# A change to a kernel

A Trainium2 kernel in raw Bass. Each change is traced through the code before it is run; then its result is given, and at the end why.

## The inputs

From the reference program:

~~~python
D_MODEL = 1024
BATCH = 1
SEQ = 256
DEPTH = 2
DEC_BATCH = 8
DEC_SEQ = 1
PAST_LEN = 2048
PAGE_SIZE = 128
N_EVEN = (DEPTH + 1) // 2
N_ODD = DEPTH // 2
MIX_WIDTH = D_MODEL
GLA_HEADS = 4
GLA_VALUE = MIX_WIDTH // 2
GLA_DV = GLA_VALUE // GLA_HEADS
GLA_DK = GLA_DV // 2
GLA_LOWRANK = 16
GATE_NORMALIZER = 16.0
GLA_CHUNK = 64
CONV_CH = MIX_WIDTH - GLA_VALUE
CONV_K = 3
IN0_WIDTHS = (GLA_HEADS * GLA_DK, GLA_HEADS * GLA_DK, GLA_VALUE, GLA_VALUE, GLA_LOWRANK,
              CONV_CH, CONV_CH, CONV_CH)
IN0_DIM = sum(IN0_WIDTHS)
S5_WIDTH = D_MODEL
S5_GROUP = 16
S5_GROUPS = S5_WIDTH // S5_GROUP
S5_STATE = 64
D_FF = 11 * 256
N_EXPERTS = 8
TOP_K = 2
D_FF_EXPERT = 7 * D_MODEL // 2
EPS = 1e-6
kernel_name = "hybrid_gla_shortconv_s5_moe_decode_step"
~~~

The reference program's inputs, by name, type and shape:

~~~text
x_prompt: float32 [1, 256, 1024]
x_sample: float32 [8, 1, 1024]
c_prompt: float32 [1, 1024]
c_sample: float32 [8, 1024]
state_gla: float32 [8, 1, 4, 64, 128]
state_conv: float32 [8, 1, 2, 512]
state_s5_re: float32 [8, 1, 64, 64]
state_s5_im: float32 [8, 1, 64, 64]
w_ada: float32 [2, 1024, 6144]
b_ada: float32 [2, 6144]
g_norm: float32 [2, 4, 1024]
w_in0: float32 [1, 1024, 3088]
w_gate_up: float32 [1, 16, 256]
b_gate_up: float32 [1, 256]
g_head_norm: float32 [1, 128]
w_conv: float32 [1, 3, 512]
w_out0: float32 [1, 1024, 1024]
w_ffn_gate: float32 [1, 1024, 2816]
w_ffn_up: float32 [1, 1024, 2816]
w_ffn_down: float32 [1, 2816, 1024]
w_in1: float32 [1, 1024, 1024]
s5_a_re: float32 [1, 64, 64]
s5_a_im: float32 [1, 64, 64]
s5_log_dt: float32 [1, 64]
s5_b_re: float32 [1, 64, 64, 16]
s5_b_im: float32 [1, 64, 64, 16]
s5_c_re: float32 [1, 64, 16, 64]
s5_c_im: float32 [1, 64, 16, 64]
s5_d: float32 [1, 64, 16]
w_glu: float32 [1, 1024, 2048]
w_router: float32 [1, 1024, 8]
w_exp_gate: float32 [1, 8, 1024, 3584]
w_exp_up: float32 [1, 8, 1024, 3584]
w_exp_down: float32 [1, 8, 3584, 1024]
~~~

## The kernel

This version passes the check below. Parts that the changes do not touch are left out, as marked.

~~~python
from contextlib import ExitStack
import numpy as np
import concourse.bass as bass
from concourse import mybir
ALU = mybir.AluOpType
ACT = mybir.ActivationFunctionType
AX = mybir.AxisListType
F32 = mybir.dt.float32
F32R = mybir.dt.float32r
I32 = mybir.dt.int32
P = 128
D = 1024
KT = D // P
TP = 256
NS = 8
T = TP + NS
# ... lines 17 to 21 left out
QUAD = 32
# ... lines 23 to 29 left out
CHUNKS = TP // 4
# ... lines 31 to 55 left out
TILE_AT = {name: n for n, name in enumerate(SEQ)}
TILES = {name: TILE_AT[(name, 0)] for name in ("out0", "ffn", "down", "in1", "glu")}
TILES["ada1b"] = TILE_AT[("ada", 16)]
# ... lines 59 to 103 left out
def hybrid_trunk(nc, x_prompt, x_sample, c_prompt, c_sample, state_gla, state_conv, state_s5_re, state_s5_im,
# ... lines 105 to 108 left out
    with ExitStack() as ctx:
# ... lines 110 to 128 left out
        csT = sb("csT", [P, KT, QUAD])
# ... lines 130 to 154 left out
        def tile_bank(n):
            return bank[0 if TILES["ada1b"] <= n < TILES["glu"] else n % 4]
# ... lines 157 to 200 left out
        uT = view(0, KT, T)
        y_tok = view(0, KT, 4, CHUNKS)
        u_in = view(2112, KT, 4, CHUNKS + 2 * NS)
# ... lines 204 to 212 left out
        steps_t = view(11248, CHUNKS)
# ... lines 214 to 218 left out
        not_first = view(12432, CHUNKS)
# ... lines 220 to 224 left out
        turn_cos = shaped(fT_flat[:, 0:2048], (KT, 4, CHUNKS))
        turn_sin = shaped(sq_flat[:, 0:2048], (KT, 4, CHUNKS))
        pads, mats = plain_hi[0:2], plain_lo[0:2]
        turns, turn_tmp = (shaped(w[1][:, :], (S5T, CHUNKS)) for w in (plain_hi, plain_lo))
# ... lines 229 to 231 left out
        k_mat = [shaped(x[:, 1024:1536], (4, 4, QUAD)) for x in mats]
        k_pad = [shaped(x[:, 1536:1664], (4, QUAD)) for x in mats]
        lag_rows = [x[:, 1664:1792] for x in mats]
        work = [shaped(plain_parts[:, 1024 * i:1024 * i + 1024], (4, 4, CHUNKS)) for i in range(2)]
        x_in = [shaped(plain_parts[:, 2048 + 584 * i:2632 + 584 * i], (2, 4, CHUNKS + NS + 1)) for i in range(2)]
        decay = [shaped(plain_parts[:, 3216 + 256 * i:3472 + 256 * i], (4, CHUNKS)) for i in range(2)]
# ... lines 238 to 250 left out
        before = view(9352, P)
# ... lines 252 to 270 left out
        earlier = view(10344, EXPERTS, EXPERTS)
# ... lines 272 to 288 left out
        turn_rows = nc.dram_tensor("turn_rows", (2 * P, S5T * CHUNKS), F32).ap()
# ... lines 290 to 299 left out
        acc_full, acc_free, row_t, mod_ready = (sem(n) for n in ("acc_full", "acc_free", "row_t", "mod_ready"))
# ... lines 301 to 313 left out
        steps_ready, c_now_ready, turns_ready, table_ready, table_saved, cos_loaded, sin_loaded, u_cleared, k_cleared, u_first, u_second = (
            sem(n) for n in ("steps_ready", "c_now_ready", "turns_ready", "table_ready", "table_saved",
                             "cos_loaded", "sin_loaded", "u_cleared", "k_cleared",
                             "u_first", "u_second"))
        b_pad_ready, c_pad_ready, tr_full, b_mat_ready, lag_full, lag_copied, k_full, k_pad_ready, k_mat_ready = (
            sem(n) for n in ("b_pad_ready", "c_pad_ready", "tr_full", "b_mat_ready", "lag_full", "lag_copied", "k_full", "k_pad_ready",
                             "k_mat_ready"))
        w_full, w_used, w_ready, decay_ready, z_ready, xre_ready, xim_ready, xs_ready, y_full, y_used, y_moved = (
            sem(n) for n in ("w_full", "w_used", "w_ready", "decay_ready", "z_ready", "xre_ready", "xim_ready", "xs_ready", "y_full",
                             "y_used", "y_moved"))
# ... lines 324 to 343 left out
        pieces, at = [], 0
# ... lines 345 to 355 left out
        for i in range(8):
            used[DOWN_PIECES[i]] = (acc_full, TILES["down"] + i + 1) if i % 2 else (down_first, i // 2 + 1)
# ... lines 358 to 366 left out
        def place(ks, r, s):
            src = uT[QUAD * r:QUAD * r + QUAD, ks, 0:TP].rearrange("p k (c s) -> p k c s", s=4)[:, :, :, s]
            return u_in[QUAD * s:QUAD * s + QUAD, ks, r, NS:NS + CHUNKS], src
        def from_chunks(ks, r, s):
            to = hT[QUAD * r:QUAD * r + QUAD, ks, 0:TP].rearrange("p k (c s) -> p k c s", s=4)[:, :, :, s]
            return to, y_tok[QUAD * s:QUAD * s + QUAD, ks, r, :]
# ... lines 373 to 380 left out
        def split_dense_hi(act, n):
# ... lines 382 to 386 left out
            act.activation(hi, raw, ACT.Copy).then_inc(hi_ready, 1)
# ... lines 388 to 412 left out
        def split_hi(act, j, u):
            if u % 2 == 0:
                act.wait_ge(half_loaded[u // 2 % HALVES], loaded_count(j, u // 2))
            act.activation(hi_slots[u % AHEAD], raw_unit(u), ACT.Copy).then_inc(hi_ready, 1)
# ... lines 417 to 432 left out
        def turned(i):
            half = slice(W * (i % 2), W * (i % 2) + W)
# ... lines 435 to 443 left out
        def _(sp):
# ... lines 445 to 450 left out
            def load(j, h, e, first=False):
                if not first:
                    sp.wait_ge(lo_ready, unit_count(j, 2 * (h - HALVES) + 1))
                elif h < 2 * RING:
# ... lines 455 to 517 left out
        def _(pool):
            count = [0]
            def step(ins):
                count[0] += 1
                ins.then_inc(p_step, 1)
                pool.wait_ge(p_step, count[0])
# ... lines 524 to 528 left out
            for i in range(P // QUAD):
                step(pool.affine_select(out=fold[:, :], in_=fold[:, :], compare_op=ALU.not_equal, fill=1.0,
                                        base=-QUAD * i, pattern=[[-1, NC]], channel_multiplier=1))
# ... lines 532 to 560 left out
            pool.wait_ge(acc_free, TILE_AT[("in0", 15)] + 1)
# ... lines 562 to 575 left out
            pool.wait_ge(acc_free, TILE_AT[("in0", 23)] + 1)
# ... lines 577 to 580 left out
            for h in range(2):
                rows = slice(64 * h, 64 * h + 64)
# ... lines 583 to 587 left out
            for i, src in enumerate((s5_a_re, s5_a_im)):
                pool.dma_start(s5_rows[:, i, :], src[0].rearrange("(t g) p -> t (g p)", g=2)).then_inc(s5_loaded, 16)
            pool.dma_start(log_dt[:, 0:2], s5_log_dt[0].rearrange("(t g) -> t g", g=2)).then_inc(s5_loaded, 16)
            for i, src in enumerate((s5_b_re, s5_b_im)):
                pool.dma_start(b_raw[:, i, :], src).then_inc(s5_loaded, 16)
            pool.dma_start(d_col[96:P, :], s5_d).then_inc(s5_loaded, 16)
            step(pool.iota(steps_t, pattern=[[4, CHUNKS]], base=4, channel_multiplier=0,
                           allow_small_or_imprecise_dtypes=True))
            step(pool.memset(not_first, 1.0))
            pool.memset(not_first[:, 0:1], 0.0).then_inc(consts_ready, 1)
            pool.wait_ge(part_lo, PARTS_OF["ffn"] + KT)
            for i, src in enumerate((state_s5_re, state_s5_im)):
                pool.dma_start(s_rows[:, i, :], src).then_inc(c_raw_loaded, 16)
            for i, src in enumerate((s5_c_re, s5_c_im)):
                pool.dma_start(c_raw[:, i, :, :].rearrange("q t o -> q (t o)"), src).then_inc(c_raw_loaded, 16)
            pool.wait_ge(c_raw_loaded, 64)
            pool.wait_ge(table_ready, 2)
            for i, src in enumerate((turns, turn_tmp)):
                pool.dma_start(turn_rows[P * i:P * i + P, :], src.rearrange("q t c -> q (t c)")).then_inc(table_saved, 16)
            pool.wait_ge(acc_full, TILES["down"] + KT)
            pool.memset(u_in[:, :, :, 0:NS], 0.0)
            pool.memset(u_in[:, :, :, CHUNKS + NS:CHUNKS + 2 * NS], 0.0).then_inc(u_cleared, 1)
            pool.wait_ge(table_saved, 32)
            pool.wait_ge(x_ready, 2 * KT)
            pool.dma_start(turn_cos.rearrange("q k r c -> q (k r c)"), turn_rows[0:P, :]).then_inc(cos_loaded, 16)
            pool.wait_ge(h_ready, 3 * KT)
            pool.dma_start(turn_sin.rearrange("q k r c -> q (k r c)"), turn_rows[P:2 * P, :]).then_inc(sin_loaded, 16)
            pool.wait_ge(acc_full, TILES["in1"] + KT)
            for i in range(2):
                pool.memset(x_in[i][:, :, :, NS:NS + 1], 0.0)
                ins = pool.memset(k_mat[i][:, :, :, :], 0.0)
            ins.then_inc(k_cleared, 1)
            def pad_c(k):
                if k >= 2:
                    pool.wait_ge(y_full, k - 1)
                for i in range(2):
                    mask = (half_rows, minus_half_rows)[i]
                    ins = pool.tensor_tensor(c_pad[k % 2][:, i, :, :].rearrange("q r (s g o) -> q (r s) g o", g=2, o=16),
                                             bview(c_steps[i][:, 4 * k:4 * k + 4, :, :].rearrange("q r s o -> q (r s) o"),
                                                   [P, 16, 2, 16], 2),
                                             bview(mask[:, :], [P, 16, 2, 16], 1, 3), ALU.mult)
                ins.then_inc(c_pad_ready, 1)
            pad_c(0)
            for k in range(KT):
                if k >= 2:
                    pool.wait_ge(z_ready, 2 * k - 2)
                pool.tensor_tensor(decay[k % 2], bview(cols[:, 3, 4 * k:4 * k + 4], [P, 4, CHUNKS], 2),
# ... lines 635 to 640 stand in the diff
                pool.dma_start(b, s_out_rows[:, 2 * i:2 * i + 2, :]).then_inc(s5_stored, 16)
            pool.wait_ge(s5_stored, 64)
            pool.wait_ge(glu_ready, KT)
            pool.iota(slots, pattern=[[1, P]], base=0, channel_multiplier=0, allow_small_or_imprecise_dtypes=True)
            pool.iota(lot_row, pattern=[[-P, EXPERTS]], base=P * (EXPERTS - 1), channel_multiplier=0,
                      allow_small_or_imprecise_dtypes=True)
            pool.iota(first_row, pattern=[[P, EXPERTS]], base=P + 1, channel_multiplier=0,
                      allow_small_or_imprecise_dtypes=True)
            pool.iota(lot_expert, pattern=[[1, EXPERTS], [0, 2]], base=0, channel_multiplier=0,
                      allow_small_or_imprecise_dtypes=True)
            pool.memset(y_job, 0.0).then_inc(y_ready, 2)
            pool.memset(x_tok[:, 2, :], 0.0)
            pool.memset(lg[:, 2, :], 0.0)
            pool.memset(valid, 1.0)
            pool.memset(tabf, 0.0)
            pool.memset(before, 1.0)
            pool.memset(slot_of, NO_SLOT).then_inc(moe_consts, 1)
            step(pool.memset(earlier, 1.0))
            pool.affine_select(out=valid[:, 2:3], in_=valid[:, 2:3], compare_op=ALU.is_gt, fill=0.0, base=NS,
                               pattern=[[0, 1]], channel_multiplier=-1)
            pool.affine_select(out=before, in_=before, compare_op=ALU.is_gt, fill=0.0, base=0,
                               pattern=[[1, P]], channel_multiplier=-1)
            pool.affine_select(out=earlier, in_=earlier, compare_op=ALU.is_gt, fill=0.0, base=0,
                               pattern=[[1, EXPERTS], [-1, EXPERTS]], channel_multiplier=0).then_inc(moe_consts, 1)
            over_f = over.rearrange("q e b -> q (e b)")
            hot_f = over_hot.rearrange("q e b -> q (e b)")
            pool.wait_ge(x_zeroed, 32)
            pool.wait_ge(rows_ready, 1)
            pool.wait_ge(xt_copied, 6)
            for b in range(3):
                rows = P if b < 2 else NS
                for i in range(2):
                    pool.indirect_dma_start(x_rows, bass.IndirectOffsetOnAxis(row_i[0:rows, i, b:b + 1], 0),
                                            x_tok[0:rows, b, :], None).then_inc(x_scattered, 16)
            def total(out, x, n):
                at = (slice(None),) * (len(x.shape) - 1)
                while n > 2:
                    n //= 2
                    low = x[at + (slice(0, n),)]
                    step(pool.tensor_tensor(low, low, x[at + (slice(n, 2 * n),)], ALU.add))
                step(pool.tensor_tensor(out, x[at + (slice(0, 1),)], x[at + (slice(1, 2),)], ALU.add))
            pool.wait_ge(over_ready, 1)
            pool.tensor_copy(tabf[:, 0:1], over_pos[:, 15:16])
            step(pool.tensor_tensor(over_at, over_pos, over_f, ALU.subtract))
            for k in range(OVER):
                step(pool.tensor_scalar(hot_f, over_at, float(k), None, ALU.is_equal))
                step(pool.tensor_tensor(hot_f, hot_f, over_f, ALU.mult))
# ... lines 688 to 699 left out
        def _(act):
# ... lines 701 to 703 left out
            def step(ins):
                count[0] += 1
                ins.then_inc(a_step, 1)
                act.wait_ge(a_step, count[0])
# ... lines 708 to 716 left out
            def evac(out, func=ACT.Copy, rows=P, n=T, **more):
                act.wait_ge(acc_full, tile[0] + 1)
                act.activation(out, tile_bank(tile[0])[0:rows, 0:n], func, **more).then_inc(acc_free, 1)
# ... lines 720 to 723 left out
            def ada(i):
                if i:
                    act.wait_ge(row_t, i)
                evac(modrow[:, :], n=W)
# ... lines 728 to 742 left out
            def token_parts(ks):
                act.activation(h_parts[0][:, ks, :], hT[:, ks, :], ACT.Copy).then_inc(part_hi, 1)
            def affine(l, part, n, parts=True):
                A, B = coefA[2 * l + part], modT[l][:, 24 * part:24 * part + 8, :]
                for k in range(KT + 1):
# ... lines 748 to 751 left out
                    if k and parts:
                        act.wait_ge(h_ready, KT * n + k)
                        token_parts(slice(k - 1, k))
            def R(name):
                return s5_rows[:, ROWS.index(name), :]
            def last_states(j):
                act.wait_ge(xre_ready, j + 1)
                act.wait_ge(xim_ready, j + 1)
                act.activation(s_last[:, :, j], xri[j % 3][:, :, TP - 1], ACT.Copy)
                act.activation(s_out[:, :, :, j], xri[j % 3][:, :, TP:T], ACT.Copy).then_inc(last_copied, 1)
# ... lines 762 to 778 left out
            def in0(*ts):
                for t in ts:
# ... lines 781 to 783 left out
                    elif OG <= role < CH_H:
# ... lines 785 to 819 left out
            def head_parts(h):
                act.wait_ge(mixed_o, h + 1)
                token_parts(slice(h, h + 1))
# ... lines 823 to 827 left out
            act.activation(oT.rearrange("p (a g) t -> p a t g", g=2)[:, :, TP:T, :], o_samples, ACT.Copy)
# ... lines 829 to 844 left out
            token_parts(slice(4, 8))
# ... lines 846 to 880 left out
            for t in range(KT):
                evac_f(t)
                if t == 3:
                    act.wait_ge(steps_ready, 1)
                    for i in range(2):
                        ins = act.activation(c_now[:, i, :, :], c_raw[:, i, :, :], ACT.Copy, scale=(1.0, -1.0)[i])
# ... lines 887 to 902 left out
            def pad_b(k):
# ... lines 904 to 906 left out
                for i in range(2):
                    for g in range(2):
                        ins = act.activation(b_pad[k % 2][:, i, :, :].rearrange("q r (s g i) -> q (r s) g i", g=2, i=16)[:, :, g, :],
                                             b_steps[i][:, 4 * k:4 * k + 4, :, :].rearrange("q r s i -> q (r s) i"),
                                             ACT.Copy, scale=half_rows[:, g:g + 1])
                ins.then_inc(b_pad_ready, 1)
            for t in range(KT):
                evac(uT[:, t, :])
                if t == 1:
                    split_dense_hi(act, 40)
                if t == 3:
                    split_dense_hi(act, 41)
                if t == 5:
                    act.wait_ge(acc_full, dense_halves[40][2])
                    pad_b(0)
            def b_mats(k):
                act.wait_ge(tr_full, k + 1)
                for i in range(2):
                    ins = act.activation(b_mat[k % 2][:, i, :, :].rearrange("q r p -> q (r p)"), bank[6 + i][:, :], ACT.Copy)
                ins.then_inc(b_mat_ready, 1)
            def copy_lags(k):
                act.wait_ge(lag_full, k + 1)
                if k >= 2:
                    act.wait_ge(k_full, k - 1)
                act.activation(lag_rows[k % 2], bank[3][:, 0:P], ACT.Copy).then_inc(lag_copied, 1)
            def k_mats(k):
                act.wait_ge(k_pad_ready, k + 1)
                act.wait_ge(k_cleared, 1)
                if k >= 2:
                    act.wait_ge(y_full, k - 1)
                for to, at, n, step_ in ((0, 0, 4, 3), (0, 1, 1, 2), (1, 2, 1, 2), (2, 3, 1, 2), (0, 2, 2, 1), (0, 3, 1, 0)):
                    ins = act.activation(k_mat[k % 2][QUAD * to:QUAD * (to + n), :, step_, :],
                                         k_pad[k % 2][QUAD * at:QUAD * (at + n), :, :], ACT.Copy)
                ins.then_inc(k_mat_ready, 1)
            def sample_states(k):
                if k >= 2:
                    act.wait_ge(y_full, k - 1)
                for i in range(2):
                    ins = act.activation(x_in[k % 2][:, i, :, 0:NS],
                                         s_state[:, i, :, 4 * k:4 * k + 4].rearrange("q s r -> q r s"), ACT.Copy)
                ins.then_inc(xs_ready, 1)
            def last_states(k):
                act.wait_ge(xre_ready, k + 1)
                act.wait_ge(xim_ready, k + 1)
                act.activation(s_last[:, :, 4 * k:4 * k + 4], x_in[k % 2][:, :, :, NS + CHUNKS], ACT.Copy)\
                    .then_inc(last_copied, 1)
            def gelu(k):
                act.wait_ge(y_full, k + 1)
                out = bank[4][:, 0:4 * (NS + CHUNKS)].rearrange("q (r c) -> q r c", r=4)
                act.activation(y_tok[:, k, :, :], out[:, :, NS:NS + CHUNKS], ACT.Gelu_apprx_tanh)
                act.activation(y_one[:, k, :, :], out[:, :, 0:NS], ACT.Gelu_apprx_tanh).then_inc(y_used, 1)
            b_mats(0)
            copy_lags(0)
            act.wait_ge(acc_full, TILES["in1"] + KT)
            pad_b(1)
            for k in range(KT + 1):
                if k + 1 < KT:
# ... lines 964 to 983 stand in the diff
                        for s_ in range(4):
                            act.activation(*from_chunks(slice(4, 7), r, s_), ACT.Copy)
                if k:
                    gelu(k - 1)
                if k + 1 < KT:
                    copy_lags(k + 1)
                if k < 4:
                    ada(16 + k)
                if k == KT - 1:
                    ada(20)
                    split_dense_hi(act, 42)
            act.wait_ge(y_used, KT)
            for r in range(2):
                for s_ in range(4):
                    act.activation(*from_chunks(slice(7, 8), r, s_), ACT.Copy)
            act.activation(hT[0:QUAD, :, TP:T], y_one[0:QUAD, :, 0, :], ACT.Copy)
# ... lines 1000 to 1006 stand in the diff
            split_dense_hi(act, 44)
            for i in range(2):
                act.wait_ge(s5_t, i + 1)
                if i == 0:
                    act.activation(out_rows.rearrange("q a b -> q (a b)"), bank[7][0:S5T, 0:256], ACT.Copy)\
                        .then_inc(s5_out, 1)
                else:
                    act.activation(s_out_rows.rearrange("q a b -> q (a b)"), bank[4][:, :], ACT.Copy)\
                        .then_inc(s5_out, 1)
            for group in (range(0, 4), range(4, 8)):
                for t in group:
                    evac(fT[:, t, :])
                for t in (*group, None):
                    if t is not None:
                        evac(zg_sig[:, t % 4, :], ACT.Sigmoid)
                    if t != group[0]:
                        last = group[-1] if t is None else t - 1
                        act.wait_ge(glu_ready, last + 1)
                        square(last, fT[:, last, :])
            root()
            ada(22)
            squares_of_x(2)
            ada(23)
            root()
            affine(1, 1, 3, parts=False)
            act.wait_ge(logits_full, 1)
            act.activation(logits_t, bank[7][0:EXPERTS, 0:T], ACT.Copy).then_inc(logits_copied, 1)
            for n in range(6):
                rows = P if n < 4 else NS
                act.wait_ge(xt_full, n + 1)
                if n >= 4:
                    act.wait_ge(moe_consts, 2)
                act.activation(x_tok[0:rows, n // 2, W * (n % 2):W * (n % 2) + W], bank[n % 4][0:rows, :], ACT.Copy)\
                    .then_inc(xt_copied, 1)
            act.wait_ge(lg_ready, 1)
            act.activation(ex, ex, ACT.Exp).then_inc(lg_ready, 1)
            def xg_hi(j, half):
                act.wait_ge(gath_full, 2 * j + half + 1)
                act.activation(xg[0][:, 4 * half:4 * half + 4, :].rearrange("q a b -> q (a b)"),
                               bank[7 if half == 0 else 2][:, :], ACT.Copy).then_inc(xg_hi_ready, 1)
            for u in range(AHEAD - 2):
                split_hi(act, 0, u)
            for half in range(2):
                xg_hi(0, half)
            for u in range(AHEAD - 2, AHEAD):
                split_hi(act, 0, u)
            def job(j):
                def ht_hi(c):
                    act.wait_ge(ht_full, NCHK * j + c + 1)
                    act.activation(h_t[c % 2][0], bank[6][:, :], ACT.Copy).then_inc(ht_hi_ready, 1)
                for u in range(NU):
# ... lines 1058 to 1073 left out
                    if h == NH - 1:
                        act.wait_ge(y_row_stored, 16 * j + 16)
                        act.activation(y_job[:, 0, :], bank[4][:, :], ACT.Copy).then_inc(y_ready, 1)
            for_jobs(act, job)
            act.activation(act_table[:, :], half_pi[:, :], ACT.Sqrt)
            for i in range(0, 10, 2):
                act.wait_ge(outs_t, i + 1)
                to, rows = turned(i)
                act.activation(to, bank[TAIL_BANKS[i % 6]][0:rows, :], ACT.Copy).then_inc(outs_copied_act, 1)
            def weighted(b):
                rows = P if b < 2 else NS
                act.wait_ge(y_gathered[b], 32)
                act.activation(y_second[b][0:rows, :], y_second[b][0:rows, :], ACT.Copy,
# ... lines 1087 to 1102 left out
        def _(dve):
            count = [0]
            norms = [0]
            def step(ins):
                count[0] += 1
                ins.then_inc(v_step, 1)
                dve.wait_ge(v_step, count[0])
# ... lines 1110 to 1143 left out
            def pre(l, part, product=None):
# ... lines 1145 to 1147 left out
                if product:
                    for k in range(KT):
                        token_parts(PARTS_OF[product] + k, slice(k, k + 1))
# ... lines 1151 to 1184 left out
            for k in range(KT):
                token_parts(PARTS_OF["in0"] + k, slice(k, k + 1))
# ... lines 1187 to 1203 left out
            dve.wait_ge(acc_free, TILE_AT[("in0", 3)] + 1)
# ... lines 1205 to 1232 left out
            for c in range(NCH):
# ... lines 1234 to 1237 left out
                for h in range(H):
                    rows, a = slice(64 * (h % 2), 64 * (h % 2) + 64), h // 2
# ... lines 1240 to 1286 left out
            token_parts(PARTS_OF["out0"], slice(0, 1))
            head(2)
            token_parts(PARTS_OF["out0"] + 1, slice(1, 2))
            split_dense_lo(dve, 14)
            token_parts(PARTS_OF["out0"] + 2, slice(4, 8))
            head(3)
            for h in (2, 3):
                token_parts(PARTS_OF["out0"] + 1 + h, slice(h, h + 1))
# ... lines 1295 to 1337 left out
            for t in range(FT):
# ... lines 1339 to 1344 left out
                dve.wait_ge(acc_free, TILES["ffn"] + group[0] + len(group) + t + 1)
# ... lines 1346 to 1380 left out
            dve.wait_ge(acc_full, TILES["ffn"] + 2 * FT)
# ... lines 1382 to 1387 left out
            by_step = bview(steps_t, [P, S5T, CHUNKS], 1)
            def times_steps(out, n):
                return dve.tensor_tensor(out, by_step, bview(cols[:, n, :], [P, S5T, CHUNKS], 2), ALU.mult)
# ... lines 1391 to 1420 left out
            for k in range(KT):
                token_parts(PARTS_OF["in1"] + k, slice(k, k + 1))
            for n in range(40, 42):
                split_dense_lo(dve, n)
            dve.wait_ge(u_cleared, 1)
            def place_rows(ks, r):
                for s_ in range(4):
                    dve.tensor_copy(*place(ks, r, s_))
                for at, s_ in ((0, 0), (CHUNKS + NS, 3)):
                    ins = dve.tensor_copy(u_in[QUAD * s_:QUAD * s_ + QUAD, ks, r, at:at + NS],
                                          uT[QUAD * r:QUAD * r + QUAD, ks, TP:T])
                return ins
            dve.wait_ge(acc_free, TILES["in1"] + 4)
            for r in range(4):
                rows_placed = place_rows(slice(0, 4), r)
            rows_placed.then_inc(u_first, 1)
            def turn_back(k):
                wk, cos, sin = work[k % 2], turn_cos[:, k, :, :], turn_sin[:, k, :, :]
                re, im = (bank[1 + i][:, 0:4 * (CHUNKS + NS)].rearrange("q (r c) -> q r c", r=4) for i in range(2))
# ... lines 1440 to 1446 left out
                dve.tensor_tensor(wk[:, 0, :, :], cos, re[:, :, 0:CHUNKS], ALU.mult)
                dve.tensor_tensor(wk[:, 1, :, :], sin, im[:, :, 0:CHUNKS], ALU.mult)
                dve.tensor_tensor(wk[:, 2, :, :], cos, im[:, :, 0:CHUNKS], ALU.mult)
                dve.tensor_tensor(wk[:, 3, :, :], sin, re[:, :, 0:CHUNKS], ALU.mult)
                for i, x in enumerate((re, im)):
                    ins = dve.tensor_tensor(s_out[:, i, :, 4 * k:4 * k + 4].rearrange("q s r -> q r s"),
                                            s_in[:, i, :, 4 * k:4 * k + 4].rearrange("q s r -> q r s"),
                                            x[:, :, CHUNKS:CHUNKS + NS], ALU.add)
                ins.then_inc(w_used, 1)
            def lags(k):
                dve.wait_ge(k_full, k + 1)
                if k >= 2:
                    dve.wait_ge(k_mat_ready, k - 1)
                for pair in range(2):
                    of_pair = bank[3][:, P + 64 * pair:P + 64 * pair + 64].rearrange("q (x o) -> q x o", o=16)[:, 0:4:3, :]
                    ins = dve.tensor_tensor(k_pad[k % 2][:, 2 * pair:2 * pair + 2, :].rearrange("q r (g o) -> q r g o", g=2),
                                            bview(of_pair, [P, 2, 2, 16], 2),
                                            bview(group_mask[:, :], [P, 2, 2, 16], 1, 3), ALU.mult)
                step(ins)
                last = k_pad[k % 2][96:P, :, :]
                for r in range(4):
                    ins = dve.scalar_tensor_tensor(out=last[:, r, :], in0=ident[96:P, 96:P],
                                                   scalar=d_col[96:P, 4 * k + r:4 * k + r + 1], in1=last[:, r, :],
                                                   op0=ALU.mult, op1=ALU.add)
                ins.then_inc(k_pad_ready, 1)
            def scans(k):
                wk = work[k % 2]
                dve.wait_ge(w_used, k + 1)
                dve.tensor_tensor(wk[:, 0, :, :], wk[:, 0, :, :], wk[:, 1, :, :], ALU.add)
                dve.tensor_tensor(wk[:, 2, :, :], wk[:, 2, :, :], wk[:, 3, :, :], ALU.subtract).then_inc(w_ready, 1)
                dve.wait_ge(decay_ready, k + 1)
                dve.wait_ge(w_ready, k + 1)
                for i in (0, 2):
                    flat = wk[:, i, :, :].rearrange("q r c -> q (r c)")
                    dve.tensor_tensor_scan(flat, decay[k % 2].rearrange("q r c -> q (r c)"), flat, 0.0, ALU.mult, ALU.add)\
                        .then_inc(z_ready, 1)
            def rotate(k):
                wk, x = work[k % 2], x_in[k % 2][:, :, :, NS + 1:]
                dve.wait_ge(k_cleared, 1)
                dve.wait_ge(z_ready, 2 * k + 2)
                if k >= 2:
                    dve.wait_ge(y_full, k - 1)
                    dve.wait_ge(last_copied, k - 1)
                dve.tensor_tensor(x[:, 0, :, :], turn_cos[:, k, :, :], wk[:, 0, :, :], ALU.mult)
                dve.tensor_tensor(wk[:, 1, :, :], turn_sin[:, k, :, :], wk[:, 2, :, :], ALU.mult)
                dve.tensor_tensor(x[:, 1, :, :], turn_sin[:, k, :, :], wk[:, 0, :, :], ALU.mult)
                step(dve.tensor_tensor(wk[:, 3, :, :], turn_cos[:, k, :, :], wk[:, 2, :, :], ALU.mult))
                dve.tensor_tensor(x[:, 0, :, :], x[:, 0, :, :], wk[:, 1, :, :], ALU.subtract).then_inc(xre_ready, 1)
                dve.tensor_tensor(x[:, 1, :, :], x[:, 1, :, :], wk[:, 3, :, :], ALU.add).then_inc(xim_ready, 1)
            for k in range(KT):
                turn_back(k)
# ... lines 1498 to 1515 stand in the diff
                for r in range(2, 4):
                    for s_ in range(4):
                        dve.tensor_copy(*from_chunks(ks, r, s_))
            for r in range(2, 4):
                ins = dve.tensor_copy(hT[QUAD * r:QUAD * r + QUAD, :, TP:T], y_one[0:QUAD, :, r, :])
            ins.then_inc(y_moved, 1)
            for k in range(KT):
                token_parts(PARTS_OF["glu"] + k, slice(k, k + 1))
            mod_rows(20)
            for n in (43, 44):
                split_dense_lo(dve, n)
            for t in range(KT):
                for n in {0: (45, 46, 47), 2: (48,), 4: (49,)}.get(t, ()):
                    split_dense_lo(dve, n)
                dve.wait_ge(acc_free, TILES["glu"] + 4 * (t // 4) + 4 + t + 1)
                dve.tensor_tensor(fT[:, t, :], fT[:, t, :], zg_sig[:, t % 4, :], ALU.mult).then_inc(glu_ready, 1)
                if t == 4:
                    mod_rows(21)
                    dve.wait_ge(mod_ready, 22)
                    coefs(1, 0, "post")
                    coefs(1, 1, "pre")
            post(1, 0)
            mod_rows(22)
            pre(1, 1)
            mod_rows(23)
            dve.wait_ge(mod_ready, 24)
            coefs(1, 1, "post")
            dve.wait_ge(moe_consts, 2)
            dve.wait_ge(lg_full, 1)
            dve.tensor_copy(lg[:, 0:2, :], bank[7][:, 0:16].rearrange("q (b e) -> q b e", e=EXPERTS))
            step(dve.tensor_copy(lg[0:NS, 2, :], bank[7][0:NS, 16:24]))
            by_e = lambda x: x.rearrange("q (b e) f -> q b e f", e=EXPERTS)
            mine, other = bview(lg, [P, 3, EXPERTS, EXPERTS], 3), bview(lg, [P, 3, EXPERTS, EXPERTS], 2)
            dve.tensor_reduce(m_tok, lg, AX.X, ALU.max)
            dve.tensor_tensor(by_e(cmp_a), other, mine, ALU.is_gt)
            step(dve.tensor_tensor(by_e(cmp_b), other, mine, ALU.is_equal))
            dve.tensor_tensor(ex, lg, bview(m_tok, [P, 3, EXPERTS], 2), ALU.subtract).then_inc(lg_ready, 1)
            step(dve.tensor_tensor(by_e(cmp_b), by_e(cmp_b), bview(earlier, [P, 3, EXPERTS, EXPERTS], 1), ALU.mult))
            step(dve.tensor_tensor(cmp_a, cmp_a, cmp_b, ALU.add))
            step(dve.tensor_reduce(slot_of.rearrange("q b e -> q (b e)"), cmp_a, AX.X, ALU.add))
            step(dve.tensor_scalar(sel, slot_of, 1.5, None, ALU.is_lt))
            dve.wait_ge(lg_ready, 2)
            step(dve.tensor_tensor(comb, ex, sel, ALU.mult))
            step(dve.tensor_tensor(sel, sel, bview(valid, [P, 3, EXPERTS], 2), ALU.mult))
            dve.tensor_reduce(d_tok, comb, AX.X, ALU.add).then_inc(sel_ready, 1)
            dve.wait_ge(sel_ready, 1)
# ... lines 1562 to 1665 left out
        def _(pe):
# ... lines 1667 to 1672 left out
            def step(ins):
                count[0] += 1
                ins.then_inc(t_step, 1)
                pe.wait_ge(t_step, count[0])
            def next_tile():
                n = tile[0]
                if TILES["ada1b"] <= n <= TILES["glu"]:
                    pe.wait_ge(acc_free, n)
                elif n >= 4:
                    pe.wait_ge(acc_free, n - 3)
# ... lines 1683 to 1691 left out
            def ada_part(w, out, ks):
                for k in ks:
                    at = QUAD * (k % 4)
                    ins = mm(out[at:at + QUAD, :], csT[:, k, :], w[:, k, :], k < 4, k >= 4)
                if k == KT - 1:
                    ins.then_inc(acc_full, 1)
            def ada(i):
                ada_part(loaded(ada_piece[i]), next_tile(), range(KT))
            def ada_rows(i):
                pe.wait_ge(acc_free, TILE_AT[("ada", i)] + 1)
# ... lines 1702 to 1714 left out
            def dense(tiles, product=None, squares=False, first=0):
                for t in range(first, first + tiles):
# ... lines 1717 to 1723 left out
                    for at, k in enumerate(ks):
                        if t == 0 and product == "out0":
                            pe.wait_ge(part_lo, PARTS_OF[product] + (1, 2, 3, 3, 3, 3, 4, 5)[at])
                        elif t == 0 and product:
# ... lines 1728 to 1776 left out
            pe.wait_ge(acc_free, TILE_AT[("glr", 0)] + 1)
# ... lines 1778 to 1788 left out
            pe.wait_ge(acc_free, TILE_AT[("in0", 7)] + 1)
# ... lines 1790 to 1815 left out
            for b in range(2):
                pe.wait_ge(tok_copied, 4 + b)
                for h in (0, 2, 1, 3):
                    rows, a = slice(64 * (h % 2), 64 * (h % 2) + 64), h // 2
                    cols_ = slice(P * b, P * b + P)
# ... lines 1821 to 1827 left out
            for c in range(NCH):
                b, rows = c // 2, slice(64 * (c % 2), 64 * (c % 2) + 64)
# ... lines 1830 to 1874 left out
            for h in range(H):
# ... lines 1876 to 1879 left out
                rows, a = slice(64 * (h % 2), 64 * (h % 2) + 64), h // 2
# ... lines 1881 to 1909 left out
                        for h in range(2):
                            at = 256 * i + P * h
                            ins = pe.transpose(bank[4][:, at:at + P], s_rows[:, i, P * h:P * h + P], ident[:, :])
                    ins.then_inc(s5_cols_t, 1)
            ada(13)
            for i in range(4):
                outs = [next_tile()[:, 0:T] for _ in range(2)]
                for half in range(2):
                    w = loaded(DOWN_PIECES[2 * i + half])
                    kts = range(half * FT // 2, (half + 1) * FT // 2)
                    if i == 0:
                        pe.wait_ge(hid_ready, kts[-1] + 1)
                    for j, out in enumerate(outs):
                        ins = product(out, w, P * j, hid, kts, half == 0, half == 1)
                        if half == 1:
                            ins.then_inc(acc_full, 1)
                    if half == 0:
                        ins.then_inc(down_first, 1)
                if i == 0:
                    ada_rows(13)
                if i:
                    mean_square([2 * i - 2, 2 * i - 1])
            mean_square([KT - 2, KT - 1])
            ada(14)
            ada_rows(14)
            ada(15)
            mean_square()
            ada_rows(15)
            dense(KT, "in1")
            def turns_of_b(k):
                pe.wait_ge(b_pad_ready, k + 1)
                if k:
                    pe.wait_ge(b_mat_ready, k)
                for i in range(2):
                    for r in range(4):
                        ins = pe.transpose(bank[6 + i][:, P * r:P * r + P], b_pad[k % 2][:, i, r, :], ident[:, :])
                ins.then_inc(tr_full, 1)
            def lag_products(k):
                if k:
                    pe.wait_ge(k_pad_ready, k)
                for i in range(2):
                    for r in range(4):
                        pair = c_now[:, i, 4 * k + r // 2 * 2:4 * k + r // 2 * 2 + 2, :].rearrange("q t o -> q (t o)")
                        ins = mm(bank[3][QUAD * r:QUAD * r + QUAD, 0:P], pair, b_pad[k % 2][:, i, r, :], i == 0, i == 1)
                ins.then_inc(lag_full, 1)
            def turn_lags(k):
                pe.wait_ge(lag_copied, k + 1)
# ... lines 1957 to 1963 stand in the diff
                for i in range(2):
                    for r in range(4):
                        ins = mm(bank[1 + i][:, n * r:n * r + n], b_mat[k % 2][:, i, r, :], u_in[:, k, r, NS:], True, True)
                ins.then_inc(w_full, 1)
            def outputs(k):
                for ready in (c_pad_ready, k_mat_ready, xs_ready, xre_ready, xim_ready):
                    pe.wait_ge(ready, k + 1)
                if k:
                    pe.wait_ge(y_used, k)
                n = CHUNKS + NS
                for r in range(4):
                    out = bank[4][:, n * r:n * r + n]
                    mm(out, k_mat[k % 2][:, r, :, :].rearrange("q s m -> q (s m)"), u_in[:, k, r, 0:n], True, False)
                    for i in range(2):
                        ins = mm(out, c_pad[k % 2][:, i, r, :], x_in[k % 2][:, i, r, 0:n], False, i == 1)
                ins.then_inc(y_full, 1)
            pe.wait_ge(c_now_ready, 1)
            pe.wait_ge(acc_free, TILES["in1"] + KT)
            turns_of_b(0)
            lag_products(0)
            chunk_sums(0)
            turn_lags(0)
            for k in range(KT + 1):
                if k + 1 < KT:
                    turns_of_b(k + 1)
                if k:
                    outputs(k - 1)
                if k + 1 < KT:
                    lag_products(k + 1)
                    chunk_sums(k + 1)
                    turn_lags(k + 1)
                if 1 <= k <= 4:
                    ada_rows(15 + k)
                if k < 4:
                    ada(16 + k)
                if k == KT - 1:
                    ada(20)
            ada_rows(20)
            ada(21)
            pe.wait_ge(last_copied, KT)
            for i in range(2):
                ins = pe.transpose(bank[7][0:S5T, P * i:P * i + P], s_last[:, i, :], ident[:, :])
            ins.then_inc(s5_t, 1)
            pe.wait_ge(w_used, KT)
            pe.wait_ge(y_used, KT)
            flat = s_out.rearrange("q i s t -> q i (s t)")
            for i in range(2):
                for h in range(2):
                    ins = pe.transpose(bank[4][:, 256 * i + P * h:256 * i + P * h + P], flat[:, i, P * h:P * h + P],
                                       ident[:, :])
            ins.then_inc(s5_t, 1)
            dense(2, "glu")
            ada_rows(21)
            dense(10, first=2)
            mean_square(range(4))
            dense(4)
            mean_square(range(4, KT))
            ada(22)
            ada_rows(22)
            ada(23)
            mean_square()
            ada_rows(23)
            pe.wait_ge(s5_out, 2)
            pe.wait_ge(router_loaded, 16)
            for k in range(KT):
                pe.wait_ge(h_ready, 3 * KT + k + 1)
                ins = mm(bank[7][0:EXPERTS, 0:T], router_w[:, k, :], hT[:, k, :], k == 0, k == KT - 1)
            ins.then_inc(logits_full, 1)
            def token_rows(src, n, full, at):
                b, cols_ = n // 2, slice(P * (n // 2), min(P * (n // 2) + P, T))
                rows = cols_.stop - cols_.start
                for q in range(4):
                    ins = pe.transpose(bank[at][0:rows, P * q:P * q + P], src[:, 4 * (n % 2) + q, cols_], ident[:, :])
                ins.then_inc(full, 1)
            for n in range(4):
                token_rows(hT, n, xt_full, n % 4)
            pe.wait_ge(logits_copied, 1)
            for b in range(3):
                rows = P if b < 2 else NS
                ins = pe.transpose(bank[7][0:rows, EXPERTS * b:EXPERTS * b + EXPERTS],
                                   logits_t[:, P * b:P * b + rows], ident[0:EXPERTS, 0:EXPERTS])
            ins.then_inc(lg_full, 1)
            for n in range(4, 6):
                pe.wait_ge(xt_copied, n - 3)
                token_rows(hT, n, xt_full, n % 4)
# ... lines 2049 to 2125 left out
            for i in range(10):
# ... lines 2127 to 2129 left out
                for q in range(4):
                    k, at = 4 * (i % 2) + q, slice(P * q, P * q + P)
                    if i < 4:
                        ins = pe.transpose(out[:, at], xT[:, k, P * (i // 2):P * (i // 2) + P], ident[:, :])
                    elif i < 6:
                        ins = mm(out[:, at], coefG[3][:, k, 0:1].broadcast_to([P, P]), ident[:, :], True, True)
                    elif i < 8:
# ... lines 2137 to 2146 left out
def states_laid_out(inputs):
# ... lines 2148 to 2155 left out
    out["s5_d"] = inputs["s5_d"][0].reshape(S5T, 2, 16).transpose(1, 2, 0).reshape(QUAD, S5T)
# ... lines 2157 to 2201 left out
~~~

## The check

Each version is built for the chip and then run in the instruction-level simulator with its race detector on. The run must end, and the outputs must be finite and agree with the reference within bounds. A version can fail by a data race, a semaphore race, a deadlock, NaN or inf, wrong values, a read of memory that it has not written, or a refusal by the build. The simulator fills memory that was never written with NaN and refuses most reads of bytes that still belong to an earlier tile.

## Change 1, to the kernel above

~~~diff
--- before.py
+++ after.py
@@ -635,6 +635,31 @@
                                    bview(not_first, [P, 4, CHUNKS], 1), ALU.mult).then_inc(decay_ready, 1)
                 if k + 1 < KT:
                     pad_c(k + 1)
+                if k < 2:
+                    if k == 0:
+                        pool.wait_ge(acc_free, TILES["in1"] + KT)
+                    pool.wait_ge(c_pad_ready, k + 2)
+                    for r in (2 * k, 2 * k + 1):
+                        for s_ in range(4):
+                            step(pool.tensor_copy(*place(slice(4, 8), r, s_)))
+                        for at, s_ in ((0, 0), (CHUNKS + NS, 3)):
+                            placed = pool.tensor_copy(u_in[QUAD * s_:QUAD * s_ + QUAD, 4:8, r, at:at + NS],
+                                                      uT[QUAD * r:QUAD * r + QUAD, 4:8, TP:T])
+                            if r < 3 or at == 0:
+                                step(placed)
+                    if k == 1:
+                        placed.then_inc(u_second, 1)
+                        pool.wait_ge(u_second, 1)
+                elif k >= 4:
+                    pool.wait_ge(decay_ready, k + 1)
+                    pool.wait_ge(c_pad_ready, min(k + 2, KT))
+                    pool.wait_ge(y_used, 4)
+                    for s_ in range(4):
+                        moved = pool.tensor_copy(*from_chunks(slice(0, 4), k - 4, s_))
+                        if k < KT - 1 or s_ < 3:
+                            step(moved)
+                    if k == KT - 1:
+                        moved.then_inc(y_moved, 1)
             pool.wait_ge(s5_out, 2)
             for i, (a, b) in enumerate(((s5_re_prompt, s5_re_sample), (s5_im_prompt, s5_im_sample))):
                 pool.dma_start(a[0, 0].rearrange("(t g) p -> t (g p)", g=2), out_rows[:, i, :]).then_inc(s5_stored, 16)
@@ -964,20 +989,12 @@
                     b_mats(k + 1)
                 if k + 2 < KT:
                     pad_b(k + 2)
-                if k in (1, 2):
-                    act.wait_ge(u_cleared, 1)
-                    for s_ in range(4):
-                        act.activation(*place(slice(4, 8), k + 1, s_), ACT.Copy)
-                    for at, s_ in ((0, 0), (CHUNKS + NS, 3)):
-                        ins = act.activation(u_in[QUAD * s_:QUAD * s_ + QUAD, 4:8, k + 1, at:at + NS],
-                                             uT[QUAD * (k + 1):QUAD * (k + 1) + QUAD, 4:8, TP:T], ACT.Copy)
-                    if k == 2:
-                        ins.then_inc(u_second, 1)
                 if k < KT:
                     sample_states(k)
-                    k_mats(k)
                 if k:
                     last_states(k - 1)
+                if k < KT:
+                    k_mats(k)
                 if k == KT:
                     act.wait_ge(y_used, KT - 1)
                     for r in range(2):
@@ -1000,7 +1017,7 @@
             act.activation(hT[QUAD:2 * QUAD, :, TP:T], y_one[0:QUAD, :, 1, :], ACT.Copy).then_inc(y_moved, 1)
             ada(21)
             act.wait_ge(c_pad_ready, KT)
-            act.wait_ge(y_moved, 2)
+            act.wait_ge(y_moved, 3)
             for k in range(KT):
                 token_parts(slice(k, k + 1))
             split_dense_hi(act, 43)
@@ -1498,18 +1515,8 @@
                 lags(k)
                 scans(k)
                 rotate(k)
-                if 1 <= k <= 2:
-                    dve.wait_ge(acc_free, TILES["in1"] + KT)
-                    rows_placed = place_rows(slice(4, 8), k - 1)
-                    if k == 2:
-                        rows_placed.then_inc(u_second, 1)
                 if 1 <= k <= 4:
                     mod_rows(15 + k)
-                if k >= KT - 2:
-                    dve.wait_ge(y_used, 4)
-                    for r in (2 * k - 12, 2 * k - 11):
-                        for s_ in range(4):
-                            dve.tensor_copy(*from_chunks(slice(0, 4), r, s_))
             split_dense_lo(dve, 42)
             for seen, ks in ((KT - 1, slice(4, 7)), (KT, slice(7, 8))):
                 dve.wait_ge(y_used, seen)
@@ -1957,7 +1964,7 @@
                 pe.transpose(bank[3][:, P:2 * P], lag_rows[k % 2], ident[:, :]).then_inc(k_full, 1)
             def chunk_sums(k):
                 pe.wait_ge(b_mat_ready, k + 1)
-                pe.wait_ge(*((u_first, 1) if k < 4 else (u_second, 2)))
+                pe.wait_ge((u_first, u_second)[k // 4], 1)
                 if k:
                     pe.wait_ge(w_used, k)
                 n = CHUNKS + NS
~~~

### Trace

1. The diff, in order.
   - Pool, k < 2: eight `place` copies and four edge copies per trip from `uT` into `u_in[:, 4:8]`. Waits on `acc_free` and `c_pad_ready`, increment of `u_second`.
   - Pool, k >= 4: `from_chunks(slice(0, 4), k - 4, s_)`, from `y_tok` to `hT`. Waits on `decay_ready`, `c_pad_ready`, `y_used`, increment of `y_moved`.
   - ACT: its `place` block goes, with its `u_cleared` wait. `k_mats(k)` moves behind `last_states(k - 1)`.
   - ACT: `wait_ge(y_moved, 2)` becomes 3.
   - DVE: `place_rows(slice(4, 8), ...)` and the `from_chunks(slice(0, 4), ...)` copies go, with waits on `acc_free` and `y_used`.
   - PE: `chunk_sums` waits `(u_first, u_second)[k // 4]` for 1.

2. Coverage of the placements. Pool trip 0 takes r = 0, 1 and trip 1 takes r = 2, 3, each for s_ = 0..3 and both edges. The old split was DVE r = 0, 1 and ACT r = 2, 3, also on k-tiles 4:8. The edge operands match `place_rows`: columns 0..7 on partitions 0:32, columns 72..79 on 96:128. All four r are covered once.

3. Counting `u_second`. `if r < 3 or at == 0: step(placed)` skips only r = 3, at = 72, which is the final copy of trip 1. That one takes `placed.then_inc(u_second, 1)`, so no instruction gets two increments. The total is 1; PE asks for `u_first` >= 1 at k = 0..3 and `u_second` >= 1 at k = 4..7. DVE still gives `u_first` once, from `rows_placed.then_inc(u_first, 1)`. Every earlier copy was waited for by `step`, so the increment covers all of them.

4. Does Pool read `uT` too early? Trip 0 has `pool.wait_ge(acc_free, TILES["in1"] + KT)`, and `acc_free` is incremented by the evacuation that wrote `uT[:, t, :]`. All eight tiles are there, and trip 1 follows in Pool order.

5. Can the edge copies collide with the clearing memsets of `u_in`? Both run on Pool. The second memset carries `u_cleared`, and Pool itself never waits on it. But the copies stand behind `pool.wait_ge(c_pad_ready, k + 2)`. At k = 0 that is 2, given by `pad_c(0)` and `pad_c(1)`, both queued well after the memsets. Before them Pool also waits on `acc_full` of `in1`. The GPSIMD cores may run apart, by the Trainium skill's GPSIMD page, but completion of a later instruction on all cores means each core has passed the memset. A given partition of `u_in` is also written by its own core both times. Ordered.

6. Is a copy from partitions 32r to 32s legal on Pool? Starts are 0, 32, 64, 96 with 32 partitions, partition step one row, both operands in SBUF. GPSIMD is barred from PSUM, and none is touched. The skill page warns about a Pool instruction reading partitions that another core wrote just before; it describes a stale read to be cured by a wait, and does not state a refusal. Here the sources were written by ACT, and each copy is followed by a `step` wait. The Trainium skill does not say outright that a shifted `tensor_copy` is accepted on this engine, so some doubt remains.

7. Overlap of `uT` and `y_tok`, both at view offset 0. `uT` tile k is elements 264k to 264k + 264; `y_tok` tile k is 256k to 256k + 256. `uT[:, 4:8]` is 1056..2112. `gelu(0..3)` writes 0..1024, clear of it. `gelu(4)` writes 1024..1280 and would destroy `uT` tile 4. It waits `y_full` >= 5; `outputs(4)` runs on PE at k = 5, after `chunk_sums(4)` at k = 3 waited on `u_second`. So Pool's reads are finished. `gelu(0)` touches only tile 0, whose placement `u_first` already fenced through `chunk_sums(0)`.

8. Can trip 1 of Pool stall PE? Before it, `pad_c(2)` waits `y_full` >= 1. That comes from `outputs(0)` on PE at k = 1, which needs `c_pad_ready` 1, `k_mat_ready` 1, `xs_ready` 1 and rotate 0. Rotate 0 needs `decay_ready` 1, issued by Pool at k = 0 before the copies. PE first asks for `u_second` at its k = 3. Pool's remaining wait, `c_pad_ready` 3, is met by its own `pad_c(2)`. No cycle.

9. Pool at k = 4. `decay_ready` >= 5 and `c_pad_ready` >= 6 are its own; `pad_c(5)` needs `y_full` >= 4. Then `y_used` >= 4 needs `gelu(3)`, in ACT trip 4 after `b_mats(5)`, `pad_b(6)`, `sample_states(4)`, `last_states(3)`, `k_mats(4)`. `k_mats(4)` needs `lags(4)`, which precedes `scans(4)`. `scans(5)`, the first to need `decay_ready` 6, comes later still. Nothing up to `gelu(3)` needs Pool's next trip. At k = 7, `min(9, 8)` = 8 is exactly the number of `pad_c` calls.

10. Data of the moved copies: k - 4 gives r = 0, 1, 2, 3 on k-tiles 0:4, the set DVE did at k = 6, 7. Sources are elements 0..1024 of `y_tok`, complete at `y_used` 4, since `gelu` puts the increment on its second activation. Destinations in `hT` are k-tiles 0:4, prompt columns; ACT and DVE write 4:8 and sample columns, so they are disjoint.

11. Do old readers of `hT` still run when Pool writes it earlier? The `in1` split reads `hT` on ACT and DVE. PE's `dense` waits for `part_lo` before consuming, and `y_used` 4 lies after all `in1` tiles through PE and ACT. No printed line reads `hT` during the loop. Left-out lines could alias it, but the printed ones show none.

12. `y_moved`: Pool gives 1 at k = 7, s_ = 3 (the other fifteen copies are stepped), DVE gives 1, ACT gives 1. The sole printed wait is for 3, the whole total, so no subset can meet it. ACT's `token_parts` then reads `hT`. DVE's glu `token_parts` body is left out; it already had to see ACT's share of `hT`, and that body decides how.

13. `k_mats` moved. `last_states(k - 1)` waits for `rotate(k - 1)`; `k_mats(k)` waits for `lags(k)`, which DVE issues after `rotate(k - 1)`. The new order therefore waits for nothing that the old one would not have reached. Its `y_full` wait for slot k % 2 stays, and `last_copied` comes sooner if anything. At k = 0 there is no `last_states`.

14. Waits removed. DVE's `acc_free` wait guarded only `place_rows`; bank reads in `turn_back` follow PE, which itself waits `acc_free` of `in1`. DVE's `y_used` 4 is superseded by `wait_ge(y_used, seen)` at 7 and 8. ACT's `u_cleared` wait guarded only its deleted copies.

15. Weighing: no fault was found. The riskiest new access is Pool reading `uT[:, 4:8]` while `y_tok` grows over it, closed by `chunk_sums(4)` waiting `u_second` before `y_full` can reach 5. The partition-shifted copies on Pool and the unseen DVE `token_parts` body carry the remaining doubt. The forecast is a pass.

Verdict before the run: it passes the check (chance of passing: 83 in 100).

### Result

The version passed the check.

## Why change 1 passed

A near version failed with a data race:

~~~text
RaceCondition: Serialization hazard (Pool instruction with Q7 core 2 writing SBUF partitions 32-47 then Pool instruction with Q7 core 0 writing SBUF partitions 32-47): the earlier instruction is Pool instruction #79 and engine Pool is only synchronized with Pool instructions through #60 when the current instruction issues; two Q7 cores both reading, or both writing, the same 16 SBUF partitions at the same time can corrupt data and hang the Pool engine (seen on trn2 hardware). Make the Pool engine wait for the earlier instruction's completion before it issues the current one.
Earlier instruction:
[cut]
~~~

From that version to this one:

~~~diff
--- before.py
+++ after.py
@@ -639,16 +639,24 @@
                     if k == 0:
                         pool.wait_ge(acc_free, TILES["in1"] + KT)
+                    pool.wait_ge(c_pad_ready, k + 2)
                     for r in (2 * k, 2 * k + 1):
                         for s_ in range(4):
-                            pool.tensor_copy(*place(slice(4, 8), r, s_))
+                            step(pool.tensor_copy(*place(slice(4, 8), r, s_)))
                         for at, s_ in ((0, 0), (CHUNKS + NS, 3)):
                             placed = pool.tensor_copy(u_in[QUAD * s_:QUAD * s_ + QUAD, 4:8, r, at:at + NS],
                                                       uT[QUAD * r:QUAD * r + QUAD, 4:8, TP:T])
+                            if r < 3 or at == 0:
+                                step(placed)
                     if k == 1:
                         placed.then_inc(u_second, 1)
+                        pool.wait_ge(u_second, 1)
                 elif k >= 4:
+                    pool.wait_ge(decay_ready, k + 1)
+                    pool.wait_ge(c_pad_ready, min(k + 2, KT))
                     pool.wait_ge(y_used, 4)
                     for s_ in range(4):
                         moved = pool.tensor_copy(*from_chunks(slice(0, 4), k - 4, s_))
+                        if k < KT - 1 or s_ < 3:
+                            step(moved)
                     if k == KT - 1:
                         moved.then_inc(y_moved, 1)
@@ -1986,6 +1994,4 @@
                 if k + 1 < KT:
                     turns_of_b(k + 1)
-                if k < 4:
-                    ada(16 + k)
                 if k:
                     outputs(k - 1)
@@ -1996,4 +2002,6 @@
                 if 1 <= k <= 4:
                     ada_rows(15 + k)
+                if k < 4:
+                    ada(16 + k)
                 if k == KT - 1:
                     ada(20)
~~~

The likeliest break is Pool's partition-shifted writes. The Q7 cores of a Pool compute instruction count from its operand's start partition; the message has core 0 on partitions 32-47. A full-height instruction such as `pad_c`'s `tensor_tensor` therefore has core 2 on partitions 32-47. `place(slice(4, 8), r, 1)` writes from partition 32, so there it is core 0. By the message, two cores both writing the same 16 partitions unsynchronized is a hazard, whatever columns they touch.

The near version issued the copies straight behind `pad_c(k + 1)`. It reported core 2, then core 0, on 32-47, with Pool instruction #79 outstanding and synchronization only through #60. The earlier instruction's text is cut. It must span from partition 0 past 32, so it is likely `pad_c(1)`'s last instruction or a neighbour, and the later one likely the first s_ = 1 copy. The versions also differ in the place of `ada(16 + k)` on PE, which puts no wait between Pool's instructions.

Here `pool.wait_ge(c_pad_ready, k + 2)` drains the full-height work before the copies. `step(...)` separates the copies, and `pool.wait_ge(u_second, 1)` covers the last placement before the next full-height instruction. For k >= 4, `decay_ready` and `c_pad_ready` do the same; at k = 7 no `pad_c` follows, so `decay_ready` 8 is the one that counts. The final copy increments `y_moved`; ACT waits for 3 before the work that leads to `s5_out`, on which Pool waits.

On a chip. No chip run of this version is shown, and a pass in the simulator leaves that open.

The trace in hindsight. Steps 3, 5 and 9 quote most of the deciding waits, but not for their real purpose.

Step 5 is false in "A given partition of `u_in` is also written by its own core both times": partitions 32-47 belong to core 2 in the full-height memset and to core 0 in a copy starting at 32. Its wait still orders them.

Step 6 is false in "each copy is followed by a `step` wait": 23 of 24 placements and 15 of 16 `from_chunks` copies are stepped; the others increment `u_second` and `y_moved`.

Step 15 ranks the `uT`/`y_tok` overlap as riskiest and misses the core hazard.

The pass settles step 6's doubt over shifted copies for the build and simulator only. Steps 11 and 12 rested partly on left-out lines.

To carry over. When copies that start at partition 32, 64 or 96 move to Pool, recount the Q7 cores from each operand's start partition, and check a completion wait between neighbouring Pool instructions whose cores then meet on the same 16 partitions, even at different columns.
